# A change to a kernel

A Trainium2 kernel in raw Bass for eight cores. Each change is traced through the code before it is run; then its result is given, and at the end why.

## The inputs

From the reference program:

~~~python
D_MODEL = 1024
BATCH = 2
SEQ = 8192
DEPTH = 2
DEC_BATCH = 16
DEC_SEQ = 2048
PAST_LEN = 128
POOL_WIDTH = D_MODEL
N_POOL_GROUPS = 4
POOL_GROUP = POOL_WIDTH // N_POOL_GROUPS
POOL_WINDOWS = (2, 4, 8, 16)
CONV_WIDTH = D_MODEL
CONV_K = 3
IN_COLS = POOL_WIDTH + 3 * CONV_WIDTH + 2 * D_MODEL
FFN_HIDDEN = ((8 * D_MODEL // 3 + 255) // 256) * 256
EPS = 1e-6
kernel_name = "hybrid_pool_shortconv_encoder"
def setup_inputs(seed: int = 0) -> dict:
    key = jax.random.key(seed)
    ks = jax.random.split(key, 16)
    f32 = jnp.float32
    x_prompt = jax.random.normal(ks[0], (BATCH, SEQ, D_MODEL), f32)
    x_sample = jax.random.normal(ks[1], (DEC_BATCH, DEC_SEQ, D_MODEL), f32)
    w_in = jax.random.normal(ks[2], (DEPTH, D_MODEL, IN_COLS), f32) * D_MODEL ** -0.5
    pool_w = jax.random.normal(ks[3], (DEPTH, N_POOL_GROUPS, POOL_GROUP, POOL_GROUP), f32) * POOL_GROUP ** -0.5
    pool_scale = 1.0 + 0.1 * jax.random.normal(ks[4], (DEPTH, POOL_WIDTH), f32)
    conv_w = jax.random.normal(ks[5], (DEPTH, CONV_K, CONV_WIDTH), f32) * CONV_K ** -0.5
    w_out = jax.random.normal(ks[6], (DEPTH, D_MODEL, D_MODEL), f32) * D_MODEL ** -0.5
    w_ffn_gate = jax.random.normal(ks[7], (DEPTH, D_MODEL, FFN_HIDDEN), f32) * D_MODEL ** -0.5
    w_ffn_up = jax.random.normal(ks[8], (DEPTH, D_MODEL, FFN_HIDDEN), f32) * D_MODEL ** -0.5
    w_ffn_down = jax.random.normal(ks[9], (DEPTH, FFN_HIDDEN, D_MODEL), f32) * FFN_HIDDEN ** -0.5
    g_pre_mix = 1.0 + 0.05 * jax.random.normal(ks[10], (DEPTH, D_MODEL), f32)
    g_post_mix = 1.0 + 0.05 * jax.random.normal(ks[11], (DEPTH, D_MODEL), f32)
    g_pre_ffn = 1.0 + 0.05 * jax.random.normal(ks[12], (DEPTH, D_MODEL), f32)
    g_post_ffn = 1.0 + 0.05 * jax.random.normal(ks[13], (DEPTH, D_MODEL), f32)
    return {"x_prompt": x_prompt, "x_sample": x_sample, "w_in": w_in, "pool_w": pool_w,
            "pool_scale": pool_scale, "conv_w": conv_w, "w_out": w_out, "w_ffn_gate": w_ffn_gate,
            "w_ffn_up": w_ffn_up, "w_ffn_down": w_ffn_down, "g_pre_mix": g_pre_mix,
            "g_post_mix": g_post_mix, "g_pre_ffn": g_pre_ffn, "g_post_ffn": g_post_ffn}
~~~

## The kernel

This version passes the check below. Parts that the changes do not touch are left out, as marked.

~~~python
import contextlib
import numpy as np
import concourse.bass as bass
import concourse.mybir as mybir
from concourse.bass_utils import run_bass_kernel_spmd
F32 = mybir.dt.float32
BF16 = mybir.dt.bfloat16
AF = mybir.ActivationFunctionType
ALU = mybir.AluOpType
NCORES = 8
D = 1024
KC = 8
FF = 2816
JC = 22
DEPTH = 2
PAD = 8
HALO = 16
SEG = 2048
UW = SEG + 2 * HALO
BLK = 516
BLK_HALF = BLK // 2
JH = JC // 2
JW = JH * 128
WX = BLK + 2 * PAD
WIN = (2, 4, 8, 16)
EPS = 1e-6
# ... lines 27 to 47 stand in the diff
FULL = {"vc": KC, "gb": KC, "od": KC, "gu": JC, "dc": 2 * KC}
AC_OF = {"wo": 0, "pp": 0, "x2": 1, "dn": 2}
RS_OF = {"wo": 0, "dn": 0, "pp": 1, "nd": 1, "x2": 1}
# ... lines 51 to 62 left out
PH = _phases()
NPH = len(PH)
def halves(w):
    return 1 if w <= 512 else 2
class Order:
    def __init__(self, plan):
        self.steps = []
        self.num = {}
# ... lines 71 to 81 left out
        self.copied = {}
# ... lines 83 to 85 left out
        self.bank = {}
        self.before = {}
# ... lines 88 to 100 left out
        self.credit = None
# ... lines 102 to 115 left out
    def load(self, kind, l, i, use, off=0, nel=None, keep=True):
# ... lines 117 to 134 left out
        kind, l, i, off0, nel, keep = self.plan[u]
# ... lines 136 to 159 left out
        self.units.append(dict(kind=kind, l=l, i=i, cast=cast, pos=pos, parts=parts, at=at, store=store,
                               former=sorted(set(former)), source=self.copied.get(key)))
# ... lines 162 to 179 left out
        self.bank[me] = b
        self.before[me] = [self.tenant[b + h] for h in range(n)]
# ... lines 182 to 193 left out
    def defer(self, nmm, steps, tag):
        self.waiting.append([nmm, list(steps), tag])
# ... lines 196 to 202 left out
    def drain(self, tag):
        while any(it[2] == tag for it in self.waiting):
            self.run_step()
    def tick(self, nmm, parts=1):
# ... lines 207 to 215 left out
        while self.waiting and self.waiting[0][0] <= 0 and self.credit >= 1:
            self.run_step()
            self.credit -= 1
        self.credit = min(self.credit, 1)
# ... lines 220 to 234 left out
    def square(self, name, p, k):
        if k > 0:
            self.take_sq(name, p, k)
        else:
            self.ac_before[name, p] = self.ac_user[AC_OF[name]]
            self.ac_user[AC_OF[name]] = (name, p)
        self.counted("sq_" + name, p, k)
    def norm(self, name, p, w):
# ... lines 243 to 256 left out
    def prep_squares(self, p):
        return [lambda: self.put("edge", p)] + [(lambda k=k: self.square("pp", p, k)) for k in range(KC)]
    def prep_steps(self, p):
        w = PH[p][5] + 2 * PAD
        return ([None] * 3 + [lambda: self.norm("pp", p, w)] + [None] * 2
                + [(lambda k=k: self.counted("hm", p, k)) for k in range(KC)])
# ... lines 263 to 274 left out
    def convert(self, *after):
        if self.todo and self.converting:
# ... lines 277 to 280 left out
            if k == "dc":
                for m in QUARTER.values():
                    self.copied["dc", 1, 4 * i + m] = ("cv", q % NCV, n)
            else:
                self.copied[k, 1, i] = ("cv", q % NCV, n)
# ... lines 286 to 298 stand in the diff
                if part == 2:
                    for m in SUM_AT.values():
                        self.copied["dd", l, NSUM * c + m] = ("wq", 0, 16 * (q + 1))
# ... lines 302 to 322 left out
    def gates(self, p, c, un, fresh=True, hook=None):
# ... lines 324 to 337 left out
        if not hook:
            self.group("b", p, c, n=n)
# ... lines 340 to 346 stand in the diff
        for c in range(KC + 1):
            if c < KC:
# ... lines 349 to 351 left out
    def chain_mix(self, p):
        def first():
            self.norm("wo", p, PH[p][5])
        def step(k):
# ... lines 356 to 358 left out
            if k >= 2:
                if p == 0:
                    self.counted("sq_x0", p, k - 2)
                else:
                    self.square("x2", p, k - 2)
        def second():
            self.norm("x2", p, PH[p][5])
        def store():
            if p < NPH - 1:
                self.put("x_store", p)
        def done():
            if p + 2 < NPH:
# ... lines 371 to 377 stand in the diff
        def first():
            self.norm("dn", p, PH[p][5])
        def step(k):
            self.counted("of_mul", p, k)
            if p == NPH - 1:
# ... lines 383 to 386 left out
    def w_out(self, p):
        l, w = PH[p][0], PH[p][5]
        for c in range(KC):
            un = self.load("od", l, c, ("od", p, c))
            self.group("wo", p, c, n=halves(w))
            self.release(un, "wo", p, c)
# ... lines 393 to 428 stand in the diff
                for h in range(2):
                    i = 4 * (c % 4) + ((1, 2), (0, 3))[c // 4][h]
                    us.append(self.load("dc", 0, i, ("dc", p, c, h), keep=p > 3 or i % 3 == p - 1))
                self.group("dc", p, c, n=halves(w), mm=JC)
                for un in us:
                    self.release(un, "dc", p, c)
                self.counted("of_copy", p, c)
                self.square("dn", p, c)
                self.weight_sums(p, JC + c)
# ... lines 438 to 474 left out
    def first_two(self):
# ... lines 476 to 507 left out
        self.w_out(0)
        for v in range(len(tail) + 1):
            if v < len(tail):
                front(*tail[v])
            if v > 0:
                gates(*tail[v - 1])
# ... lines 514 to 524 stand in the diff
            self.mixer(p)
            if p + 1 < NPH:
                self.defer(0, self.prep_squares(p + 1), ("s", p + 1))
                self.defer(0, self.prep_steps(p + 1), ("p", p + 1))
            self.gate_up(p - 1, True)
# ... lines 530 to 532 left out
        self.gate_up(NPH - 1)
# ... lines 534 to 540 left out
    def wait_ge(self, sem, value):
        if self.had.get(sem.name, 0) < value:
            self.had[sem.name] = value
            self.e.wait_ge(sem, value)
# ... lines 545 to 554 left out
def build_nc():
# ... lines 556 to 565 left out
    yout = nc.dram_tensor("yout", [3, 128, KC, SEG], F32, kind="ExternalOutput").ap()
    x1 = nc.dram_tensor("x1", [3, 128, KC, UW], F32, kind="Internal").ap()
    wcs = nc.dram_tensor("wcs", [DEPTH, 4, 128, 2048], BF16, kind="Internal").ap()
    full = {"vc": wvc, "gb": wgb, "od": wod, "gu": wgu, "dc": wqd.rearrange("l c q p n -> l (c q) p n"), "pt": wpt, "pw": pwd}
    half = {k: nc.dram_tensor("h" + k, [DEPTH, n, 128, UNIT[k]], BF16, kind="Internal").ap()
            for k, n in FULL.items()}
    half["dd"] = nc.dram_tensor("hdd", [DEPTH, 4 * NSUM, 128, JW], BF16, kind="Internal").ap()
    first_pass = Order(None)
    order = Order(first_pass.asked)
    steps, num, units = order.steps, order.num, order.units
    with contextlib.ExitStack() as es:
        def sb(name, shape, dt):
            return es.enter_context(nc.sbuf_tensor(name, shape, dt))
        x_ts = [sb(f"x_t{i}", [128, KC, WX], F32) for i in range(2)]
# ... lines 580 to 587 stand in the diff
        sgt = [sb(f"sg{i}", [128, BLK], F32) for i in range(NSG)]
        sqt = [sb(f"sq{i}", [128, WX], BF16) for i in range(NSQ)]
        acs = [sb(f"ac{i}", [128, WX], F32) for i in range(3)]
        sms = [sb(f"sm{i}", [128, WX], BF16) for i in range(3)]
        rss = [sb(f"rs{i}", [128, WX], F32) for i in range(2)]
# ... lines 593 to 595 left out
        onef = sb("onef", [128, 1], F32)
        epst = sb("epst", [128, 1], F32)
        cs = sb("cs", [128, NCONST], F32)
# ... lines 599 to 609 stand in the diff
            return hid[:, first:second + 1:second - first, 0:w]
        def sem(name):
            return es.enter_context(nc.semaphore(name))
        made = {k: sem("made_" + k) for k in ("v", "c", "u", "ga", "gb", "b", "pt", "wo", "g", "up", "dc", "dn", "nm",
# ... lines 614 to 619 left out
        glu_step, om_scaled, hf_made, of_scaled = (
            sem("glu_step"), sem("om_scaled"), sem("hf_made"), sem("of_scaled"))
        first_summed, halves_summed, part_summed = sem("first_summed"), sem("halves_summed"), sem("part_summed")
        hm_made, edges_done, squared_v, x_added_v, x_last_v = (
            sem("hm_made"), sem("edges_done"), sem("squared_v"), sem("x_added_v"), sem("x_last_v"))
        gated, sum_added, x_added, x_last_p = sem("gated"), sem("sum_added"), sem("x_added"), sem("x_last_p")
# ... lines 626 to 631 left out
        y_added = [sem(f"y_added{i}") for i in range(4)]
# ... lines 633 to 636 left out
        wc_stored = [sem(f"wc_stored{i}") for i in range(2)]
# ... lines 638 to 712 left out
        def of_whole(p, k):
            if p < PS:
                return [(out_step, out_steps["of_copy", p, k])]
# ... lines 716 to 721 stand in the diff
            if user[0] == "v":
                return of_whole(user[1], user[2] + 4)[0]
            if user[0] == "g":
                return glu_step, 2 * num["glu", *user[1:]]
            return mix_step, 3 * num["mix", *user[1:]]
        def sq_freed(user):
            if user[0] == "nd":
                return made["nd"], num[user]
# ... lines 730 to 745 left out
        def x_updated(p, k):
            if (p, k) in x_add_v:
                return x_added_v, x_add_v[p, k]
            return x_added, x_add_p[p, k]
# ... lines 750 to 758 left out
        def cc(i):
            return cs[:, i:i + 1]
# ... lines 761 to 764 left out
        def bank(*tenant, w):
            n = len(order.before[tenant])
            return pv(order.bank[tenant], n, w // n)
        def sv(ap, n):
            return ap if n == 1 else ap.rearrange("p (t n) -> p t n", t=n)
# ... lines 770 to 783 left out
        def tensor_program(e):
# ... lines 785 to 791 left out
            for s in steps:
                kind = s[0]
                if kind in ("v", "c", "u", "ga", "gb", "b"):
# ... lines 795 to 822 left out
                    if h == n - 1:
                        mm.then_inc(made[kind], 1)
                elif kind == "pt":
# ... lines 826 to 836 left out
                    mm.then_inc(made["pt"], 1)
                elif kind == "wo":
# ... lines 839 to 849 left out
                    if h == n - 1:
                        mm.then_inc(made["wo"], 1)
                elif kind in ("g", "up"):
# ... lines 853 to 865 left out
                    if h == n - 1:
                        mm.then_inc(made[kind], 1)
                elif kind == "dc":
                    p, c, h = s[1:]
                    ow = PH[p][5]
                    n = halves(ow)
                    w = ow // n
                    us = [order.unit_of["dc", p, c, i] for i in range(2)]
# ... lines 874 to 885 stand in the diff
                    p, c, m = s[1:]
                    w = PH[p][5] // 2
                    u = order.unit_of["dn", p, c, m]
                    if m in ON:
                        pe.wait_ge(*part_done(p, c, ON[m]))
                    else:
                        bank_ready(("dn", p, c, m), 0)
                    weights_ready(u)
                    if m == 1:
                        pe.wait_ge(glu_step, 2 * num["glu", p, JH - 1])
                    elif m == 5:
                        pe.wait_ge(first_summed, num["hs1", p, JH - 1])
                    elif m in (2, 3):
                        pe.wait_ge(glu_step, 2 * num["glu", p, JC - 1])
                    else:
                        pe.wait_ge(halves_summed, 2 * num["hs2", p, JH - 1])
# ... lines 902 to 905 left out
                    mm.then_inc(made["dn"], 1)
                elif kind == "nm":
# ... lines 908 to 911 left out
                    if name == "x2" and p == 0:
# ... lines 913 to 916 left out
                        mm.then_inc(made["nm"], 1)
                    else:
# ... lines 919 to 924 left out
                        if h == n - 1:
                            mm.then_inc(made["nm"], 1)
                elif kind == "nd":
# ... lines 928 to 938 left out
                    mm.then_inc(made["nd"], 1)
        def scalar_program(e):
            act = Engine(e)
            def square(name, p, k, src, w, n, s):
                if k == 0:
                    if order.ac_before[name, p] is not None:
                        act.wait_ge(*ac_freed(order.ac_before[name, p]))
                    dst = acct[name]
                else:
                    if order.sq_before[name, p, k] is not None:
                        act.wait_ge(*sq_freed(order.sq_before[name, p, k]))
                    dst = sqt[order.sq[name, p, k]]
                e.activation(out=sv(dst[:, 0:w], n), in_=src, func=AF.Square).then_inc(squared, 1)
            for s in steps:
                kind = s[0]
                if kind == "cv_copy":
# ... lines 955 to 957 left out
                    act.wait_ge(made["v"], num["v", p, c])
# ... lines 959 to 964 left out
                elif kind == "up_copy":
# ... lines 966 to 968 left out
                    act.wait_ge(made["u"], num["u", p, c])
# ... lines 970 to 977 left out
                elif kind == "conv":
# ... lines 979 to 985 left out
                    e.activation(out=T(T_YB[(f - 1) % 2], o0, o1), in_=T(T_CV[(f - 1) % 2], o0, o1), func=AF.Copy,
                                 scale=cc(PH[p][0] * 64 + 48 + c)).then_inc(yb_begun, 1)
                elif kind == "sig":
                    user = s[1:]
                    what, p, c = user
# ... lines 991 to 994 left out
                    act.wait_ge(made[what], num[what, p, c])
# ... lines 996 to 1004 left out
                elif kind == "pt_copy":
                    l, g, kp = s[1:]
                    b = order.bank["pt", l, g, kp]
                    act.wait_ge(made["pt"], num["pt", l, g, kp])
                    if l == 1:
                        act.wait_ge(made["wo"], num["wo", g + 2, KC - 1])
                        if g > 1:
                            act.wait_ge(copies["wc"][g % 2], order.copied["cs", 1, g - 2][2])
                    dst = staged(l, g).rearrange("p h (k c) -> p h k c", k=KC)[:, :, 2 * kp:2 * kp + 2, :]
                    e.activation(out=dst, in_=pv(b, 1, 512).rearrange("p (k h c) -> p h k c", k=2, h=2),
                                 func=AF.Copy).then_inc(pt_copied, 1)
                elif kind == "part_a":
                    p, c, m = s[1:]
                    w = PH[p][5] // 2
                    act.wait_ge(made["dn"], num["dn", p, c, m])
                    if m == 1:
                        if order.sg_before["t", p, c] is not None:
# ... lines 1022 to 1029 stand in the diff
                    q, p = s[1:]
                    l, c, part = order.chunks[q]
                    lo, hi = QCUT[part]
                    at = (1, 0) if p == 0 else (min(p + 1, NPH - 1), KC - 1)
# ... lines 1034 to 1042 left out
                    act.wait_ge(q_summed, 6 * (q + 1))
                    e.dma_start(out=half["dd"][l, NSUM * c:NSUM * c + NSUM, :, lo:hi].rearrange("s p n -> p s n"),
                                in_=quarter_sums(hi - lo)).then_inc(q_stored, 16)
# ... lines 1046 to 1063 stand in the diff
                    k = i // 2 + (4 if i % 2 == 0 else 0)
# ... lines 1065 to 1071 stand in the diff
                    square(name, p, c, bank("wo" if name == "wo" else "dc", p, c, w=ow), ow, halves(ow), s)
                elif kind == "sq_pp":
                    p, k = s[1:]
# ... lines 1075 to 1078 left out
                    square("pp", p, k, x_ts[p % 2][:, k, 0:hw], hw, 1, s)
                elif kind == "sq_x2":
                    p, k = s[1:]
                    ow = PH[p][5]
                    act.wait_ge(*x_updated(p, k))
                    square("x2", p, k, x_ts[p % 2][:, k, PAD:PAD + ow], ow, 1, s)
                elif kind == "sq_x0":
                    p, k = s[1:]
                    ow = PH[p][5]
                    act.wait_ge(*x_updated(p, k))
# ... lines 1089 to 1099 left out
                elif kind == "rstd":
# ... lines 1101 to 1103 left out
                    dst = rst[name][:, 0:w]
                    if name == "nd":
                        act.wait_ge(made["nd"], num["nd", p])
                        src = bank("nd", p, w=w)
                    else:
                        act.wait_ge(made["nm"], num["nm", name, p])
# ... lines 1110 to 1116 left out
                    e.activation(out=dst, in_=dst, func=AF.Exp, scale=-0.5).then_inc(rstd_step, 1)
                elif kind == "x_load":
# ... lines 1119 to 1129 left out
                    else:
                        for q in range(NPH // 2):
                            if PH[q][1] == u:
                                act.wait_ge(x_out[q % 2], 16 * (q // 2 + 1))
                                for i in range(4):
                                    act.wait_ge(y_added[i], 16 * (q + 1))
# ... lines 1136 to 1140 left out
                elif kind == "x_store":
                    p = s[1]
                    l, u, first, last, a, ow = PH[p]
                    for k in range(KC):
                        act.wait_ge(*x_updated(p, k))
                    dst = x1[u][:, :, a + HALO:a + HALO + ow] if l == 0 else yout[u][:, :, a:a + ow]
                    e.dma_start(out=dst, in_=x_ts[p % 2][:, :, PAD:PAD + ow]).then_inc(x_out[p % 2], 16)
                elif kind == "x_last":
                    p, k = s[1:]
                    if k % 2 == 0:
                        l, u, first, last, a, ow = PH[p]
                        act.wait_ge(x_last_p, k // 2 + 1)
                        e.dma_start(out=yout[u][:, k, a:a + ow],
                                    in_=x_ts[p % 2][:, k, PAD:PAD + ow]).then_inc(y_out[k], 16)
        def vector_program(e):
# ... lines 1156 to 1158 left out
            for s in steps:
# ... lines 1160 to 1171 left out
                elif kind == "cv_mul":
# ... lines 1173 to 1175 left out
                    dve.wait_ge(made["c"], num["c", p, c])
# ... lines 1177 to 1179 left out
                elif kind == "conv":
# ... lines 1181 to 1188 left out
                    e.scalar_tensor_tensor(out=T(yb, o0, o1), in0=T(cv, o0 - 1, o1 - 1), scalar=cc(cb + 40 + c),
                                           in1=T(yb, o0, o1), op0=ALU.mult, op1=ALU.add).then_inc(conv_step, 1)
                    dve.wait_ge(conv_step, 2 * f - 1)
                    e.scalar_tensor_tensor(out=T(yb, o0, o1), in0=T(cv, o0 + 1, o1 + 1), scalar=cc(cb + 56 + c),
                                           in1=T(yb, o0, o1), op0=ALU.mult, op1=ALU.add).then_inc(conv_step, 1)
                elif kind == "window":
# ... lines 1195 to 1204 left out
                    for i, (lo, hi, d0, d1) in enumerate(window_levels(o0, o1, g)):
# ... lines 1206 to 1208 left out
                        e.tensor_tensor(out=T(nx, lo, hi), in0=T(cur, lo - d0, hi - d0), in1=T(cur, lo + d1, hi + d1),
                                        op=ALU.add).then_inc(window_step, 1)
# ... lines 1211 to 1213 left out
                    for side in window_edges(p):
                        at = o0 - a if side == 0 else o1 - (a + ow - SEG) - 8
                        dve.wait_ge(window_step, n_windows)
                        e.tensor_tensor(out=T(cur, at, at + 8), in0=T(cur, at, at + 8),
                                        in1=cs[:, cor + 8 * side:cor + 8 * side + 8], op=ALU.mult).then_inc(window_step, 1)
                        n_windows += 1
                    dve.wait_ge(window_step, n_windows)
                    e.scalar_tensor_tensor(out=T(up, o0, o1), in0=T(up, o0, o1), scalar=float(-WIN[g]),
                                           in1=T(cur, o0, o1), op0=ALU.mult, op1=ALU.add).then_inc(window_step, 1)
                    n_windows += 1
                elif kind == "mix":
# ... lines 1225 to 1230 left out
                    dve.wait_ge(made["b"], num["b", p, c])
# ... lines 1232 to 1239 left out
                    if p > 1:
                        dve.wait_ge(made["wo"], num["wo", p - 1, KC - 1])
                        for g in range(max(0, p - 3)) if p < 8 else ():
                            dve.wait_ge(wc_stored[g % 2], order.copied["cs", 1, g][2])
                    e.tensor_tensor(out=m_of(p)[:, c, 0:ow], in0=ga[:, 0:ow], in1=gb[:, 0:ow],
                                    op=ALU.add).then_inc(mix_step, 1)
                elif kind == "glu":
                    p, j = s[1:]
                    ow = PH[p][5]
                    n = halves(ow)
                    tmp = sv(sgt[order.sg["g", p, j]][:, 0:ow], n)
                    dve.wait_ge(sig_step, 3 * num["sig", "g", p, j])
                    e.tensor_tensor(out=tmp, in0=bank("g", p, j, w=ow), in1=tmp, op=ALU.mult).then_inc(glu_step, 1)
                    dve.wait_ge(made["up"], num["up", p, j])
                    dve.wait_ge(glu_step, 2 * num[s] - 1)
# ... lines 1255 to 1260 stand in the diff
                        dve.wait_ge(made["dn"], num["dn", p - 1, 3, 3])
                    if p < PS:
                        e.tensor_tensor(out=sv(hid_c[:, j, 0:ow], n), in0=bank("up", p, j, w=ow), in1=tmp,
                                        op=ALU.mult).then_inc(glu_step, 1)
                    else:
                        w = ow // 2
                        q = j % JH
                        if j < JH:
                            if p > PS or q > 0:
                                dve.wait_ge(halves_summed, 2 * num["hs2", *((p, q - 1) if q else (p - 1, JH - 1))])
                            dst = hpair(hslot(1, q), NSLOT - 1, w)
                        else:
                            dst = hpair(hslot(2, q), hslot(3, q), w)
                        src = bank("up", p, j, w=ow)
                        e.tensor_tensor(out=dst, in0=src if n == 2 else sv(src, 2), in1=sv(tmp if n == 1 else
                                        sgt[order.sg["g", p, j]][:, 0:ow], 2), op=ALU.mult).then_inc(glu_step, 1)
                elif kind == "hs1":
                    p, q = s[1:]
                    w = PH[p][5] // 2
                    dve.wait_ge(glu_step, 2 * num["glu", p, q])
                    e.tensor_tensor(out=hid[:, hslot(5, q), 0:w], in0=hid[:, NSLOT - 1, 0:w],
                                    in1=hid[:, hslot(1, q), 0:w], op=ALU.subtract).then_inc(first_summed, 1)
                elif kind == "hs2":
                    p, q = s[1:]
                    w = PH[p][5] // 2
                    dve.wait_ge(glu_step, 2 * num["glu", p, q + JH])
# ... lines 1287 to 1293 left out
                elif kind == "part_v":
# ... lines 1295 to 1299 left out
                    dve.wait_ge(made["dn"], num["dn", p, c, m])
                    if m == 6:
                        dve.wait_ge(*part_done(p, c, 1))
                        dst, other = u, p1
                    elif m == 7:
                        dve.wait_ge(*part_done(p, c, 1))
                        if order.sg_before["v", p, c] is not None:
                            dve.wait_ge(*sg_freed(order.sg_before["v", p, c]))
# ... lines 1308 to 1320 stand in the diff
                    if k % 2 and p == 0:
                        hw = PH[p][5] + 2 * PAD
                        src = x_ts[p][:, k, 0:hw]
# ... lines 1324 to 1328 left out
                elif kind == "edge":
                    p = s[1]
                    l, u, first, last, a, ow = PH[p]
                    if l == 1:
                        xt, hw = x_ts[p % 2], ow + 2 * PAD
                        for side in window_edges(p):
# ... lines 1335 to 1339 left out
                            else:
                                dve.wait_ge(consts_in, 16)
                                e.tensor_scalar_mul(out=xt[:, :, lo:lo + PAD], in0=xt[:, :, lo:lo + PAD],
                                                    scalar1=cc(CB_MASK + side)).then_inc(edges_done, 1)
                            n_edges += 1
                elif kind == "hm":
# ... lines 1346 to 1354 left out
                    e.scalar_tensor_tensor(out=hm_of(p)[:, k, 0:hw], in0=x_ts[p % 2][:, k, 0:hw],
                                           scalar=cc(PH[p][0] * 64 + k), in1=rst["pp"][:, 0:hw], op0=ALU.mult,
                                           op1=ALU.mult).then_inc(hm_made, 1)
                elif kind == "om_mul":
                    p, k = s[1:]
# ... lines 1360 to 1366 stand in the diff
                    if (p, k) in x_add_v:
# ... lines 1368 to 1374 stand in the diff
                    dve.wait_ge(rstd_step, 2 * num["rstd", "x2", p])
                    dve.wait_ge(*x_updated(p, k))
                    if p > 0:
                        dve.wait_ge(made["up"], num["up", p - 1, JC - 1])
                    e.scalar_tensor_tensor(out=hf_t[:, k, 0:ow], in0=x_ts[p % 2][:, k, PAD:PAD + ow],
                                           scalar=cc(PH[p][0] * 64 + 16 + k), in1=rst["x2"][:, 0:ow], op0=ALU.mult,
                                           op1=ALU.mult).then_inc(hf_made, 1)
                elif kind == "of_mul":
                    p, k = s[1:]
                    ow = PH[p][5]
# ... lines 1385 to 1391 stand in the diff
                    if k % 2:
                        ow = PH[p][5]
# ... lines 1394 to 1400 stand in the diff
                kind = s[0]
                if kind == "gate_y":
# ... lines 1403 to 1410 left out
                elif kind in ("sq_wo", "sq_x2", "sq_dn", "sq_pp"):
# ... lines 1412 to 1415 left out
                    dst = sumt[name] if k == KC - 1 else acct[name]
# ... lines 1417 to 1419 left out
                    if k == KC - 1 and order.ac_before[name, p] is not None:
                        pool.wait_ge(made["nm"], num["nm", *order.ac_before[name, p]])
                    e.tensor_tensor(out=dst[:, 0:w], in0=acct[name][:, 0:w], in1=sqt[order.sq[name, p, k]][:, 0:w],
                                    op=ALU.add).then_inc(sum_added, 1)
                elif kind == "x_add":
                    p, k = s[1:]
                    if (p, k) in x_add_p:
# ... lines 1427 to 1433 stand in the diff
                        ow = PH[p][5]
# ... lines 1435 to 1441 stand in the diff
                    pool.wait_ge(of_scaled, num["of_mul", p, 2 * i + 1])
                    pool.wait_ge(x_out[p % 2], 16 * (p // 2 + 1))
                    if l == 0:
# ... lines 1445 to 1451 stand in the diff
                    lo, hi = QCUT[order.chunks[q][2]]
                    a21, a11, a12, a22 = (T(i, 0, hi - lo) for i in range(4))
# ... lines 1454 to 1458 left out
                    e.tensor_tensor(out=out[:, 0, :], in0=a21, in1=a22, op=ALU.add).then_inc(q_summed, 1)
                    pool.wait_ge(q_summed, 6 * q + 2)
                    e.tensor_tensor(out=a22, in0=a21, in1=a22, op=ALU.add).then_inc(q_summed, 1)
# ... lines 1462 to 1466 left out
                elif kind == "convert":
# ... lines 1468 to 1471 left out
                    else:
                        pool.wait_ge(made["up"], num[after])
                    if q >= NCV:
                        pool.wait_ge(w_converted[q % NCV], 16 * (q // NCV))
                    if k == "dc":
                        dst, src = half[k][1, 4 * i + 1:4 * i + 4], full[k][1, 4 * i + 1:4 * i + 4]
                    else:
                        dst, src = half[k][1, i], full[k][1, i]
                    e.dma_start(out=dst, in_=src).then_inc(w_converted[q % NCV], 16)
                elif kind == "load" and units[s[1]]["cast"]:
                    u = s[1]
                    un = units[u]
                    for v in un["former"]:
                        pool.wait_ge(made[order.freed[v][0]], num[order.freed[v]])
# ... lines 1486 to 1492 left out
        def sync_program(e):
            sp = Engine(e)
            for s in steps:
                kind = s[0]
                if kind == "start":
                    e.dma_start(out=cs[:], in_=cst[:]).then_inc(consts_in, 16)
# ... lines 1499 to 1504 left out
                elif kind == "load" and not units[s[1]]["cast"]:
                    u = s[1]
                    un = units[u]
                    for v in un["former"]:
                        sp.wait_ge(made[order.freed[v][0]], num[order.freed[v]])
# ... lines 1510 to 1524 left out
                elif kind == "wc":
                    l, g = s[1:]
                    sp.wait_ge(pt_copied, num["pt_copy", l, g, 3])
                    e.dma_start(out=wcs[l, g].rearrange("p (h n) -> p h n", h=2),
                                in_=staged(l, g)).then_inc(wc_stored[g % 2], 16)
                elif kind == "x_last":
                    p, k = s[1:]
                    if k % 2:
                        l, u, first, last, a, ow = PH[p]
                        sp.wait_ge(x_last_v, k // 2 + 1)
                        e.dma_start(out=yout[u][:, k, a:a + ow],
                                    in_=x_ts[p % 2][:, k, PAD:PAD + ow]).then_inc(y_out[k], 16)
            for i in range(2):
                sp.wait_ge(x_out[i], 16 * ((NPH - i) // 2))
            for i in range(4):
                sp.wait_ge(y_added[i], 16 * (NPH - 1))
# ... lines 1541 to 1604 left out
    for kind in range(2):
# ... lines 1606 to 1629 left out
    for core in range(NCORES):
# ... lines 1631 to 1651 left out
    for core in range(NCORES):
# ... lines 1653 to 1661 left out
~~~

## The check

Each version is built for the chip and then run in the instruction-level simulator with its race detector on. The run must end, and the outputs must be finite and agree with the reference within bounds. A version can fail by a data race, a semaphore race, a deadlock, NaN or inf, wrong values, a read of memory that it has not written, or a refusal by the build. The simulator fills memory that was never written with NaN and refuses most reads of bytes that still belong to an earlier tile. The race detector takes semaphore waits and drains, with what follows from them, as order. Queue order serves between TensorE's matmuls and transposes, except in the row-tile case below; on another engine it does not order a compute instruction's write after an earlier compute instruction's read, whatever the distance. It also counts as data races, when nothing orders them, two engines on one PSUM bank and 32-partition quadrant, reads included; two matmuls from different row tiles of one tiling mode into one bank and quadrant; and two Pool instructions in which different Q7 cores both read or both write the same 16 partitions, the cores being counted from each operand's start partition. A wait on an engine's compute instruction covers its earlier compute instructions. Most reads of SBUF or PSUM bytes last written under another tensor's name are refused, padding included.

## Change 1, to the kernel above

~~~diff
--- before.py
+++ after.py
@@ -27,21 +27,22 @@
 CB_MASK = 128
 CB_CORR = 130
 NCONST = CB_CORR + 2 * 4 * 16
-RING = 17152
+RING = 25344
 NW = 20
 NCV = 8
 NSG = 5
 NSQ = 3
-PS = 5
+PS = 6
 SEQ = ((0, 1), (0, 5), (0, 2), (0, 6), (0, 4), (1, 1), (0, 7), (1, 6), (1, 5), (0, 3), (1, 2), (1, 7), (1, 4), (2, 1),
        (2, 6), (2, 5), (1, 3), (2, 2), (2, 7), (2, 4), (3, 1), (3, 6), (3, 5), (2, 3), (3, 7), (3, 2), (3, 4), (3, 3))
 ON = {2: 1, 7: 6, 3: 5}
 QUARTER = {1: 1, 2: 2, 4: 3}
 NSUM = 4
+JORDER = tuple(j for q in range(JH) for j in (q, q + JH))
 AMID = 6
 SUM_AT = {5: 0, 6: 1, 7: 2, 3: 3}
 QCUT = ((0, 512), (512, 1024), (1024, JW))
-QPER = (1, 2, 3, 3, 3) + 6 * (2,)
+QPER = 12 * (2,)
 HGRP = {1: 0, 2: 1, 3: 2, 5: 3, 6: 4, 7: 5, 4: 6}
 NSLOT = 7 * JH + 1
 UNIT = {"vc": 2048, "gb": 3072, "cs": 1024, "od": 1024, "gu": 2048, "dd": JW, "dc": JW, "pt": 2048, "pw": 512}
@@ -286,13 +287,13 @@
     def weight_sums(self, p, i):
         per = QPER[p] if p < len(QPER) else 0
         for n in range(per):
-            if i == 9 * n + 1:
+            if i == 13 * n + 1:
                 self.chunk_of[p, n] = self.n_chunk
                 self.put("q_load", self.n_chunk, p)
                 self.n_chunk += 1
-            if i == 9 * n + 9:
+            if i == 13 * n + 9:
                 self.counted("q_sum", self.chunk_of[p, n])
-            if i == 9 * n + 11:
+            if i == 13 * n + 12:
                 q = self.chunk_of[p, n]
                 self.put("q_store", q)
                 l, c, part = self.chunks[q]
@@ -340,7 +341,7 @@
         if fresh:
             self.release(un, "b", p, c)
         self.counted("mix", p, c)
-        if c % 2 == 0:
+        if 0 < c < 7:
             self.convert("mix", p, c)
     def mixer(self, p):
         l = PH[p][0]
@@ -371,7 +372,7 @@
                 self.put("x_load", p + 2)
         adds = [(lambda k=k: step(k)) for k in range(KC + 2)]
         norm = ([second, None, None] + [(lambda k=k: self.counted("hf", p, k)) for k in range(KC)] + [None] * 4 + [done])
-        if p < 2:
+        if p == 0:
             return [first, None, None] + adds + [store, None, None], norm
         return [first, None, None] + [f for a in adds for f in (a, None)] + [store], norm
     def chain_ffn(self, p):
@@ -393,36 +394,39 @@
             self.counted("om_copy", p, c)
             self.square("wo", p, c)
         adds, norm = self.chain_mix(p)
-        if p < 2:
-            self.defer(40 if p else 8, adds + norm, ("m", p))
+        if p == 0:
+            self.defer(8, adds + norm, ("m", p))
         else:
-            self.defer(40, adds, ("m", p))
+            self.defer(40, adds, ("a", p))
             return norm
     def gate_up(self, p, amid=False):
         l, w = PH[p][0], PH[p][5]
         norm = []
         self.drain(("m", p))
-        for i, j in enumerate(j for q in range(JH) for j in (q, q + JH)):
+        for i, j in enumerate(JORDER):
             un = self.load("gu", l, j, ("gu", p, j), keep=p > 3 or j % 3 == p - 1)
             self.group("g", p, j, n=halves(w))
             self.group("up", p, j, n=halves(w))
             self.release(un, "up", p, j)
             self.take_sg("g", p, j)
             self.counted("sig", "g", p, j)
-            if i in (3, 10, 17):
+            if i == 2:
                 self.convert("up", p, j)
             self.counted("glu", p, j)
             if p >= PS:
                 self.counted("hs1" if j < JH else "hs2", p, j % JH)
             self.weight_sums(p, i)
-            if amid and i == AMID:
+            if amid and i == (AMID if p else 2):
                 self.drain(("s", p + 2))
                 norm = self.w_out(p + 1)
+                if p == 0:
+                    self.defer(0, self.prep_squares(2) + self.prep_steps(2), ("p", 2))
         if amid:
             self.defer(0, norm, ("m", p + 1))
     def down(self, p):
         l, w = PH[p][0], PH[p][5]
         self.drain(("f", p - 1))
+        self.drain(("a", p + 1))
         if p < PS:
             for c in range(KC):
                 us = []
@@ -514,11 +518,9 @@
     def body(self):
         self.put("start")
         self.first_two()
-        self.defer(150, self.prep_squares(2) + self.prep_steps(2), ("p", 2))
-        self.gate_up(0)
-        self.w_out(1)
+        self.credit = 0
+        self.gate_up(0, True)
         self.down(0)
-        self.credit = 0
         for p in range(2, NPH):
             self.drain(("p", p))
             self.converting = 4 <= p < 12
@@ -580,8 +582,7 @@
         hm_t = sb("hm_t", [128, KC, WX], BF16)
         hf_t = sb("hf_t", [128, KC, BLK], BF16)
         m_t = sb("m_t", [128, KC, BLK], BF16)
-        om_t = sb("om_t", [128, KC, BLK], F32)
-        of_t = sb("of_t", [128, KC, BLK], F32)
+        out_t = sb("out_t", [128, KC, BLK], F32)
         hid = sb("hid", [128, NSLOT, BLK_HALF], BF16)
         ring = sb("ring", [128, RING], BF16)
         tm = sb("tm", [128, 8, WX], F32)
@@ -599,11 +600,11 @@
         ones = sb("ones", [128, 128], BF16)
         psw = sb("psw", [128, DEPTH * KC], F32)
         ps = es.enter_context(nc.psum_tensor("ps", [128, 8 * 512], F32))
-        stage = of_t[:, :, :].bitcast(BF16)
         hid_flat = hid[:, :, :].rearrange("p j n -> p (j n)")
         hid_c = hid_flat[:, 0:JC * BLK].rearrange("p (j n) -> p j n", j=JC)
         hm1 = hid_flat[:, 0:KC * WX].rearrange("p (k n) -> p k n", k=KC)
         m0 = hid_c[:, 9:9 + KC, :]
+        stage = hid_flat[:, 17 * BLK:17 * BLK + KC * 1024].rearrange("p (k n) -> p k n", k=KC)
         def hslot(m, q):
             return HGRP[m] * JH + q
         def hpair(first, second, w):
@@ -716,6 +717,8 @@
             if k < 4:
                 return [part_done(p, k, 2), part_done(p, k, 3)]
             return [part_done(p, k - 4, max((4, 5), key=lambda m: num["part_v", p, k - 4, m]))]
+        def out_free(p, k):
+            return x_updated(p + 1, k) if p + 1 < NPH else (y_added[k // 2], 16 * p)
         def sg_freed(user):
             if user[0] == "t":
                 return part_done(*user[1:], 3)
@@ -874,12 +877,12 @@
                     bank_ready(("dc", p, c), h)
                     weights_ready(us[0])
                     weights_ready(us[1])
-                    pe.wait_ge(glu_step, 2 * num["glu", p, JC - 3])
-                    for j in range(JC):
-                        if j == JC - 2:
-                            pe.wait_ge(glu_step, 2 * num["glu", p, JC - 1])
+                    pe.wait_ge(glu_step, 2 * num["glu", p, JORDER[JC - 3]])
+                    for i, j in enumerate(JORDER):
+                        if i == JC - 2:
+                            pe.wait_ge(glu_step, 2 * num["glu", p, JORDER[JC - 1]])
                         mm = e.matmul(pv(order.bank["dc", p, c] + h, 1, w), lhsT=wt(us[j // JH], j % JH * 128),
-                                      rhs=hid_c[:, j, h * w:h * w + w], start=(j == 0), stop=(j == JC - 1))
+                                      rhs=hid_c[:, j, h * w:h * w + w], start=(i == 0), stop=(i == JC - 1))
                     if h == n - 1:
                         mm.then_inc(made["dc"], 1)
                 elif kind == "dn":
@@ -1022,8 +1025,8 @@
                             act.wait_ge(*sg_freed(order.sg_before["t", p, c]))
                         dst = sgt[order.sg["t", p, c]][:, 0:w]
                     else:
-                        act.wait_ge(y_added[c // 2], 16 * p)
-                        dst = of_t[:, c, 0:w]
+                        act.wait_ge(*out_free(p, c))
+                        dst = out_t[:, c, 0:w]
                     e.activation(out=dst, in_=pv(order.bank["dn", p, c, 1], 1, w),
                                  func=AF.Copy).then_inc(part_copied, 1)
                 elif kind == "q_load":
@@ -1046,18 +1049,15 @@
                 elif kind in ("om_copy", "of_copy"):
                     p, c = s[1:]
                     ow = PH[p][5]
-                    what, dst = ("wo", om_t) if kind == "om_copy" else ("dc", of_t)
+                    what = "wo" if kind == "om_copy" else "dc"
                     act.wait_ge(made[what], num[what, p, c])
-                    if kind == "om_copy":
-                        if p > 0:
-                            act.wait_ge(*x_updated(p - 1, c))
-                    elif p == 0:
-                        act.wait_ge(made["u"], num["u", 1, 0])
-                        for g in (0, 1):
-                            act.wait_ge(wc_stored[g], order.copied["cs", 0, g][2])
-                    else:
-                        act.wait_ge(y_added[c // 2], 16 * p)
-                    e.activation(out=sv(dst[:, c, 0:ow], halves(ow)), in_=bank(what, p, c, w=ow),
+                    if kind == "of_copy":
+                        act.wait_ge(*out_free(p, c))
+                    elif p == 1:
+                        act.wait_ge(*x_updated(0, c))
+                    elif p > 1:
+                        act.wait_ge(y_added[c // 2], 16 * (p - 1))
+                    e.activation(out=sv(out_t[:, c, 0:ow], halves(ow)), in_=bank(what, p, c, w=ow),
                                  func=AF.Copy).then_inc(out_step, 1)
                 elif kind == "sq_dn" and s[1] >= PS:
                     p, i = s[1:]
@@ -1065,7 +1065,7 @@
                     ow = PH[p][5]
                     for signal in of_whole(p, k):
                         act.wait_ge(*signal)
-                    square("dn", p, i, of_t[:, k, 0:ow], ow, 1, s)
+                    square("dn", p, i, out_t[:, k, 0:ow], ow, 1, s)
                 elif kind in ("sq_wo", "sq_dn"):
                     name, p, c = s[0][3:], s[1], s[2]
                     ow = PH[p][5]
@@ -1255,6 +1255,8 @@
                     if p == 0:
                         dve.wait_ge(*hm_all(1))
                         dve.wait_ge(made["wo"], num["wo", 0, KC - 1])
+                        for g in (0, 1):
+                            dve.wait_ge(wc_stored[g], order.copied["cs", 0, g][2])
                     elif p <= PS:
                         dve.wait_ge(made["dc"], num["dc", p - 1, KC - 1])
                     else:
@@ -1308,13 +1310,13 @@
                         dst, other = v, p1
                     elif m in (5, 4):
                         dve.wait_ge(*part_done(p, c, 7))
-                        dve.wait_ge(y_added[(c + 4) // 2], 16 * p)
-                        dst = of_t[:, c + 4, w:2 * w] if m == 5 else of_t[:, c + 4, 0:w]
+                        dve.wait_ge(*out_free(p, c + 4))
+                        dst = out_t[:, c + 4, w:2 * w] if m == 5 else out_t[:, c + 4, 0:w]
                         other = v
                     else:
                         dve.wait_ge(*part_done(p, c, 6))
-                        dve.wait_ge(y_added[c // 2], 16 * p)
-                        dst, other = of_t[:, c, w:2 * w], u
+                        dve.wait_ge(*out_free(p, c))
+                        dst, other = out_t[:, c, w:2 * w], u
                     e.tensor_tensor(out=dst, in0=src, in1=other, op=ALU.add).then_inc(part_summed, 1)
                 elif kind == "sq_nd":
                     p, k = s[1:]
@@ -1360,7 +1362,7 @@
                     ow = PH[p][5]
                     dve.wait_ge(rstd_step, 2 * num["rstd", "wo", p])
                     dve.wait_ge(out_step, out_steps["om_copy", p, k])
-                    e.scalar_tensor_tensor(out=om_t[:, k, 0:ow], in0=om_t[:, k, 0:ow], scalar=cc(PH[p][0] * 64 + 8 + k),
+                    e.scalar_tensor_tensor(out=out_t[:, k, 0:ow], in0=out_t[:, k, 0:ow], scalar=cc(PH[p][0] * 64 + 8 + k),
                                            in1=rst["wo"][:, 0:ow], op0=ALU.mult, op1=ALU.mult).then_inc(om_scaled, 1)
                 elif kind == "x_add":
                     p, k = s[1:]
@@ -1368,7 +1370,7 @@
                         ow = PH[p][5]
                         xk = x_ts[p % 2][:, k, PAD:PAD + ow]
                         dve.wait_ge(om_scaled, num["om_mul", p, k])
-                        e.tensor_tensor(out=xk, in0=xk, in1=om_t[:, k, 0:ow], op=ALU.add).then_inc(x_added_v, 1)
+                        e.tensor_tensor(out=xk, in0=xk, in1=out_t[:, k, 0:ow], op=ALU.add).then_inc(x_added_v, 1)
                 elif kind == "hf":
                     p, k = s[1:]
                     ow = PH[p][5]
@@ -1385,7 +1387,7 @@
                     dve.wait_ge(rstd_step, 2 * num["rstd", "dn", p])
                     for signal in of_whole(p, k):
                         dve.wait_ge(*signal)
-                    e.scalar_tensor_tensor(out=of_t[:, k, 0:ow], in0=of_t[:, k, 0:ow], scalar=cc(PH[p][0] * 64 + 24 + k),
+                    e.scalar_tensor_tensor(out=out_t[:, k, 0:ow], in0=out_t[:, k, 0:ow], scalar=cc(PH[p][0] * 64 + 24 + k),
                                            in1=rst["dn"][:, 0:ow], op0=ALU.mult, op1=ALU.mult).then_inc(of_scaled, 1)
                 elif kind == "x_last":
                     p, k = s[1:]
@@ -1394,7 +1396,7 @@
                         xk = x_ts[p % 2][:, k, PAD:PAD + ow]
                         dve.wait_ge(of_scaled, num["of_mul", p, k])
                         dve.wait_ge(*x_updated(p, k))
-                        e.tensor_tensor(out=xk, in0=xk, in1=of_t[:, k, 0:ow], op=ALU.add).then_inc(x_last_v, 1)
+                        e.tensor_tensor(out=xk, in0=xk, in1=out_t[:, k, 0:ow], op=ALU.add).then_inc(x_last_v, 1)
         def gpsimd_program(e):
             pool = Engine(e)
             for s in steps:
@@ -1427,7 +1429,7 @@
                         ow = PH[p][5]
                         xk = x_ts[p % 2][:, k, PAD:PAD + ow]
                         pool.wait_ge(om_scaled, num["om_mul", p, k])
-                        e.tensor_tensor(out=xk, in0=xk, in1=om_t[:, k, 0:ow], op=ALU.add).then_inc(x_added, 1)
+                        e.tensor_tensor(out=xk, in0=xk, in1=out_t[:, k, 0:ow], op=ALU.add).then_inc(x_added, 1)
                 elif kind == "x_last":
                     p, k = s[1:]
                     if k % 2 == 0:
@@ -1435,7 +1437,7 @@
                         xk = x_ts[p % 2][:, k, PAD:PAD + ow]
                         pool.wait_ge(of_scaled, num["of_mul", p, k])
                         pool.wait_ge(*x_updated(p, k))
-                        e.tensor_tensor(out=xk, in0=xk, in1=of_t[:, k, 0:ow], op=ALU.add).then_inc(x_last_p, 1)
+                        e.tensor_tensor(out=xk, in0=xk, in1=out_t[:, k, 0:ow], op=ALU.add).then_inc(x_last_p, 1)
                 elif kind == "y_add":
                     p, i = s[1:]
                     l, u, first, last, a, ow = PH[p]
@@ -1445,7 +1447,7 @@
                         dst = x1[u][:, 2 * i:2 * i + 2, a + HALO:a + HALO + ow]
                     else:
                         dst = yout[u][:, 2 * i:2 * i + 2, a:a + ow]
-                    e.dma_start(out=dst, in_=of_t[:, 2 * i:2 * i + 2, 0:ow],
+                    e.dma_start(out=dst, in_=out_t[:, 2 * i:2 * i + 2, 0:ow],
                                 accum_op=ALU.add).then_inc(y_added[i], 16)
                 elif kind == "q_sum":
                     q = s[1]
~~~

### Trace

1. Hunks in order.
   - Constants: `RING` 17152→25344, `PS` 5→6, new `JORDER`, `QPER` 12 phases of 2.
   - `weight_sums`: spacing 9→13, store offset 11→12.
   - `gates` and `gate_up`: convert points move.
   - `chain_mix` and `w_out`: p=1 takes the split form; adds carry tag `("a", p)`.
   - `gate_up`: `w_out(1)` now falls inside `gate_up(0, True)` at i=2, followed by the prep of phase 2.
   - `down`: drains `("a", p+1)`.
   - `body`: `credit = 0` earlier.
   - Buffers: `om_t` and `of_t` become one `out_t`; `stage` moves to `hid_flat`.
   - `out_free` is new, used by `of_copy`, `part_a` and `part_v`; `om_copy` waits on `y_added`.
   - `dc` walks `JORDER`; `glu` of phase 0 waits on `wc_stored`; renames follow.

2. Space. The ring grows by 8192 bf16 elements, 16384 bytes per partition. One buffer of 8·516·4 = 16512 bytes goes. The net is 128 bytes less, so space closes.

3. Is `stage` in bounds and disjoint from its neighbours? It starts at 17·516 = 8772 and ends at 8772+8192 = 16964; `hid` holds 78·258 = 20124. `hm1` ends at 8·532 = 4256, and `m0` covers `hid_c` 9 to 16, ending at 8772. All three are disjoint. The shape [128, 8, 1024] holds four groups of [2, 1024]; `staged` itself is left out.

4. Who overwrites `stage`? `glu` of phase 0 writes `hid_c[:, j]`, and j=17 to 21 fall on it. The store DMAs read it, and the new wait is `dve.wait_ge(wc_stored[g], order.copied["cs", 0, g][2])`, the same pair of values that guarded `of_t`. The removed `made["u"]` wait suggests that PE also reads `stage`. `glu` waits `sig_step`, `sig` waits `made[what]` of `g(0, j)`, and that matmul follows every `first_two` matmul on PE. The Trainium skill's tensor page says matmuls complete in program order, so those reads are covered, as are those of `hm1`. `m0` has `made["wo"]` of phase 0.

5. The shared `out_t`. The step order is om(0), add(0), om(1), add(1), of(0), y(0), om(2), add(2), of(1), y(1), and so on.
   - om(1) waits `x_updated(0, c)`. x_add reads `out_t[c]` after `om_mul`, so both are finished.
   - of(0) waits `out_free(0, c)` = `x_updated(1, c)`.
   - om(2) waits `y_added[c // 2]` ≥ 16, which is y(0). om(p) waits 16·(p-1), the DMAs of phases 0 to p-2.
   - of(NPH-1) waits 16·(NPH-1), phases 0 to NPH-2, after add(NPH-1) has been followed by of(NPH-2).
   The values are right. `part_a` and `part_v` write the four sub-blocks behind the same `out_free`.

6. Other readers of `out_t`. `sq_dn` for p≥PS reads it on ACT, and om(p+2) writes it on ACT, where queue order does not count. The chain is squared, summed, nm, rstd, `of_mul`, `y_add`, `y_added`, all waited, so the read is ordered. `sq_wo` reads PSUM.

7. Could later increments meet the `y_added` wait? y(p-1) needs of(p-1), which waits x_updated(p), which needs om(p). So only phases up to p-2 can have been counted when om(p) waits. No semaphore race.

8. Are the awaited steps emitted earlier? of(p) needs x_add(p+1): `self.drain(("a", p + 1))` runs first in `down`. om(p) needs `y_add(p-2)`, which sits in the `("f", p-2)` group. In `gate_up(p-1, True)` the line `self.drain(("s", p + 2))` names the preparation of phase p+1, queued behind that f group, so the FIFO drains f first. For phase 2 this is `("s", 3)` behind `("f", 0)`. For om(1), `drain(("m", 0))` emits x_add(0).

9. The last w_out, at NPH-1, is the exception: no `("s", NPH)` exists, so that drain does nothing. The f(NPH-3) group must have run out through ticks. If its `rstd` were emitted after om(NPH-1), ACT would wait for itself. In between lie `mixer(NPH-1)`, with six groups for each of eight chunks, and seven gate/up pairs, about 62 groups. The f chain holds eight `of_mul` and four y_adds plus a few pauses. The credit rate in `tick` is left out, so this closes only on that margin: 62 groups against a chain of perhaps 25 entries.

10. Start of the queue. In `gate_up(0)` the queue is a(1), then p(2), then m(1) at the loop's end. `down(0)` drains a(1), f(0) follows, and `drain(("p", 2))` precedes `mixer(2)`. x_load(2) comes from `done` of phase 0, drained by `("m", 0)`, before prep(2). hf(1), which waits `made["up"]` of (0, 21), is queued after that gate_up. Does pp(2) collide with wo(1) in accumulator 0? `first` in a(1) issues norm wo(1) before pp(2), and `square` records the former user. No cycle appears.

11. `dc` with `JORDER` = 0, 11, 1, 12, ..., 9, 20, 10, 21. The first wait is on j=20 (i=19), covering i=0 to 19; at i=20 the wait on j=21 covers 10 and 21. `start` is on i=0 and `stop` on i=21. Weight indices still follow j. This closes.

12. `PS` = 6. Phase 5 uses `hid_c` and `dc`; phase 6 first writes the slot layout, and `glu` there waits `made["dc"]` of phase 5 through `p <= PS`. `halves_summed` is skipped at p=PS, q=0. The summed weights of layer 0 need 4·3 = 12 chunks, and phases 0 to 5 give 2·6 = 12. Layer 1 gets the other 12 in phases 6 to 11.

13. `weight_sums` points: n=0 gives 1, 9, 12; n=1 gives 14, 22, 25. The load at 14 follows the sum at 9. Points 22 and 25 are JC+0 and JC+3, so they lie in `down`. For p<6 the printed loop calls `self.weight_sums(p, JC + c)`. For p≥6 the branch is left out. Formerly its points ended at 20 in those phases, so whether it calls up to JC+3 cannot be read. A loop over four c values would end exactly at 25. This remains an open dependency.

14. Ring against `NW` = 20. Could more than 20 units be live at once? The smallest long run is 28 units of 1408: 20·1408 = 28160 exceeds 25344, and 18 fill the ring exactly. Eight `od` units of 1024 lie between `gu` units of 2048: 8192+12·2048 = 32768. Those runs cannot overrun the semaphores; the allocator's code is left out.

15. Convert: six per mixer plus one per gate_up is seven, as four plus three was. The last falls at i=2 instead of i=17, so copies are ready no later. The `w_converted` wait still counts reuse of the eight semaphores.

16. Operand legality: `out_t` is fp32 SBUF, as its predecessors were. `stage` is bf16 `hid`, written by ACT and read by DMA. No new engine touches PSUM.

17. Weighing. No printed line gives a fault. The riskiest new access is om(p) writing `out_t` after y(p-2) read it, closed by `act.wait_ge(y_added[c // 2], 16 * (p - 1))`. The residual doubts are a hang at the last w_out (step 9) and the unseen calls for p≥6 (step 13). The forecast is a pass.

Verdict before the run: it passes the check (chance of passing: 77 in 100).

### Result

The version passed the check. It also gave the right result on a Trainium2 chip.

## Why change 1 passed

A near version failed with a data race:

~~~text
RaceCondition: Single-core race (core 0)
READ(hid) without proper synchronization with prior op WRITE(hid) which is DVE instruction #257, but this READ is only synchronized with DVE instructions through #256.
Prior Instruction I-57627 : DVE TensorTensor out=[dt.bfloat16@hid_set+4644:[[20124, 128], [1, 512]]] in=[dt.float32@ps_set:[[4096, 128], [1, 512]], dt.float32@sg0_set:[[516, 128], [1, 512]]] op=AluOpType.mult  update:S[glu_step]++1
[cut]
~~~

From that version to this one:

~~~diff
--- before.py
+++ after.py
@@ -39,4 +39,5 @@
 QUARTER = {1: 1, 2: 2, 4: 3}
 NSUM = 4
+JORDER = tuple(j for q in range(JH) for j in (q, q + JH))
 AMID = 6
 SUM_AT = {5: 0, 6: 1, 7: 2, 3: 3}
@@ -403,5 +404,5 @@
         norm = []
         self.drain(("m", p))
-        for i, j in enumerate(j for q in range(JH) for j in (q, q + JH)):
+        for i, j in enumerate(JORDER):
             un = self.load("gu", l, j, ("gu", p, j), keep=p > 3 or j % 3 == p - 1)
             self.group("g", p, j, n=halves(w))
@@ -877,10 +878,10 @@
                     weights_ready(us[0])
                     weights_ready(us[1])
-                    pe.wait_ge(glu_step, 2 * num["glu", p, JC - 3])
-                    for j in range(JC):
-                        if j == JC - 2:
-                            pe.wait_ge(glu_step, 2 * num["glu", p, JC - 1])
+                    pe.wait_ge(glu_step, 2 * num["glu", p, JORDER[JC - 3]])
+                    for i, j in enumerate(JORDER):
+                        if i == JC - 2:
+                            pe.wait_ge(glu_step, 2 * num["glu", p, JORDER[JC - 1]])
                         mm = e.matmul(pv(order.bank["dc", p, c] + h, 1, w), lhsT=wt(us[j // JH], j % JH * 128),
-                                      rhs=hid_c[:, j, h * w:h * w + w], start=(j == 0), stop=(j == JC - 1))
+                                      rhs=hid_c[:, j, h * w:h * w + w], start=(i == 0), stop=(i == JC - 1))
                     if h == n - 1:
                         mm.then_inc(made["dc"], 1)
~~~

The version holds because the down projection now reads `hid_c` in the order in which it was written. `glu` runs in `JORDER`: 0, 11, 1, 12, ..., 8, 19, 9, 20, 10, 21. The first wait names `JORDER[JC - 3]`, which is j=20 at index 19. A wait on a DVE instruction covers its earlier ones, so indices 0 to 19 are ready; the second wait, on j=21, covers j=10 and j=21.

The near version waited for j=`JC - 3`=19, index 17, and then read j=0, 1, 2, ... numerically. Chunks 9 (index 18) and 10 (index 20) were therefore read ahead of their wait. The message's write starts at 4644 = 9·516, which is chunk 9. The printed part of the message does not name the reader, but the version that passed differs only in the waits and the read order of the `dc` matmul, so the reader is that matmul. It was held only through #256, likely the scratch multiply of the same `glu`, awaited for a PSUM bank.

The old waits also stood in the passing kernel. There `w_out(1)` lay between `gate_up(0)` and `down(0)`, and its eight groups likely waited for the last `up` banks; `bank_ready` is left out. What covered phases 1 to 4 is not printed. The rule comes from the check's statement and the message. The near version on a chip: not run.

The trace in hindsight. The forecast was right. Step 11 decided it: it listed `JORDER`, placed j=20 at i=19 and j=21 at i=21, and matched both waits to the reads. Step 15's "copies are ready no later" is false as a general claim: the first convert of a mixer moves from c=0 to c=1, so that copy is issued one chunk later; nothing turned on it. The pass settles, for this build in the simulator, the open doubts of step 9 (whether the f chain is issued before the last `w_out`) and step 13 (the `weight_sums` calls for p≥6). Steps 8, 9, 13 and 14 rested partly on left-out lines, and step 9's "perhaps 25 entries" was a guess. Step 4's remark that PE reads `stage` was an inference from a removed wait. Step 17 named the `out_t` reuse as riskiest, while the near failure lay in the reads of step 11.

To carry over. When work between a producer loop and its consumer is moved away, check that each wait on a counter names the last item in the producer's order, not the highest index, because the moved work may have supplied the missing order.
